# Four accumulator banks for the pooling matmuls and a reordered start of the FFN down projection

A Trainium2 kernel in raw Bass, reviewed for correctness before it was run.

## The reference

~~~python
import jax
import jax.numpy as jnp
from jax import lax
import numpy as np
D_MODEL = 2048
BATCH = 1
SEQ = 256
DEPTH = 2
N_EVEN = (DEPTH + 1) // 2
N_ODD = DEPTH // 2
FOX_HEADS = 8
FOX_HEAD_DIM = 128
FOX_WIDTH = FOX_HEADS * FOX_HEAD_DIM
Q_BLOCK = 128
RWKV_HEAD_DIM = 64
RWKV_WIDTH = D_MODEL - FOX_WIDTH
RWKV_HEADS = RWKV_WIDTH // RWKV_HEAD_DIM
DECAY_RANK = 96
ICLR_RANK = 96
GATE_RANK = 256
GN_EPS = 64e-5
FOX_COLS = 3 * FOX_WIDTH + FOX_HEADS
RWKV_COLS = 3 * RWKV_WIDTH + DECAY_RANK + ICLR_RANK + GATE_RANK
IN_COLS = FOX_COLS + RWKV_COLS
POOL_WINDOWS = (2, 4, 8, 16)
POOL_GROUPS = len(POOL_WINDOWS)
POOL_GROUP_DIM = D_MODEL // POOL_GROUPS
D_FF = 5632
CONV_WIDTH = 3
RMS_EPS = 1e-6
kernel_name = 'fox_rwkv7_pool_hybrid'
def rmsnorm(x, g):
    xf = x.astype(jnp.float32)
    y = xf * lax.rsqrt(jnp.mean(xf * xf, axis=-1, keepdims=True) + RMS_EPS)
    return (y * g.astype(jnp.float32)).astype(x.dtype)
def token_shift(x):
    return jnp.pad(x, ((0, 0), (1, 0), (0, 0)))[:, :-1]
def forgetting_attention(q, k, v, log_f):
    B, S, H, Dh = q.shape
    nb = S // Q_BLOCK
    c = jnp.cumsum(log_f, axis=1)
    c_keys = c.transpose(0, 2, 1)
    q_blocks = q.reshape(B, nb, Q_BLOCK, H, Dh).transpose(1, 0, 3, 2, 4)
    c_blocks = c.reshape(B, nb, Q_BLOCK, H).transpose(1, 0, 3, 2)
    k_pos = jnp.arange(S)
    scale = Dh ** -0.5
    def one_block(args):
        i, q_i, c_i = args
        s = jnp.einsum('bhqd,bkhd->bhqk', q_i, k, preferred_element_type=jnp.float32) * scale
        s = s + (c_i[..., :, None] - c_keys[..., None, :])
        q_pos = i * Q_BLOCK + jnp.arange(Q_BLOCK)
        causal = k_pos[None, :] <= q_pos[:, None]
        s = jnp.where(causal, s, -jnp.inf)
        p = jax.nn.softmax(s, axis=-1)
        return jnp.einsum('bhqk,bkhd->bqhd', p.astype(v.dtype), v)
    out = lax.map(one_block, (jnp.arange(nb), q_blocks, c_blocks))
    return out.transpose(1, 0, 2, 3, 4).reshape(B, S, H * Dh)
def rwkv7_scan(r, log_w, k, v, a, kk):
    B, S, H, N = r.shape
    def step(state, inp):
        r_t, lw_t, k_t, v_t, a_t, kk_t = inp
        s_kk = jnp.einsum('bhvk,bhk->bhv', state, kk_t)
        state = (state * jnp.exp(lw_t)[:, :, None, :]
                 - s_kk[..., None] * (kk_t * a_t)[:, :, None, :]
                 + v_t[..., None] * k_t[:, :, None, :])
        y_t = jnp.einsum('bhvk,bhk->bhv', state, r_t)
        return state, y_t
    xs = tuple(t.transpose(1, 0, 2, 3) for t in (r, log_w, k, v, a, kk))
    state0 = jnp.zeros((B, H, N, N), jnp.float32)
    _, y = lax.scan(step, state0, xs)
    return y.transpose(1, 0, 2, 3)
def fox_rwkv_layer(x, norm_g, w_in, b_f, shift_mu, w0, w_decay_up, a0, w_iclr_up,
                   w_gate_up, k_k, k_a, r_k, gn_w, gn_b, w_out):
    B, S, _ = x.shape
    f32 = jnp.float32
    h = rmsnorm(x, norm_g)
    p = h @ w_in
    fa = p[..., :FOX_COLS]
    rw = p[..., FOX_COLS:].astype(f32)
    q, k, v, f_logit = jnp.split(fa, [FOX_WIDTH, 2 * FOX_WIDTH, 3 * FOX_WIDTH], axis=-1)
    log_f = jax.nn.log_sigmoid(f_logit.astype(f32) + b_f.astype(f32))
    hs = (B, S, FOX_HEADS, FOX_HEAD_DIM)
    o_a = forgetting_attention(q.reshape(hs), k.reshape(hs), v.reshape(hs), log_f)
    rw = rw + (token_shift(rw) - rw) * shift_mu.astype(f32)
    r, kb, vb, wd, ad, gd = jnp.split(
        rw, [RWKV_WIDTH, 2 * RWKV_WIDTH, 3 * RWKV_WIDTH,
             3 * RWKV_WIDTH + DECAY_RANK, 3 * RWKV_WIDTH + DECAY_RANK + ICLR_RANK], axis=-1)
    log_w = -jnp.exp(-jax.nn.softplus(-(w0.astype(f32) + jnp.tanh(wd) @ w_decay_up.astype(f32))) - 0.5)
    a = jax.nn.sigmoid(a0.astype(f32) + ad @ w_iclr_up.astype(f32))
    g = jax.nn.sigmoid(gd) @ w_gate_up.astype(f32)
    hr = (B, S, RWKV_HEADS, RWKV_HEAD_DIM)
    kk = (kb * k_k.astype(f32)).reshape(hr)
    kk = kk / jnp.maximum(jnp.sqrt(jnp.sum(kk * kk, axis=-1, keepdims=True)), 1e-12)
    kb = kb * (1.0 + (a - 1.0) * k_a.astype(f32))
    r_h, k_h, v_h = r.reshape(hr), kb.reshape(hr), vb.reshape(hr)
    y = rwkv7_scan(r_h, log_w.reshape(hr), k_h, v_h, a.reshape(hr), kk)
    mu = jnp.mean(y, axis=-1, keepdims=True)
    var = jnp.mean(jnp.square(y - mu), axis=-1, keepdims=True)
    y = ((y - mu) * lax.rsqrt(var + GN_EPS) * gn_w.astype(f32).reshape(RWKV_HEADS, RWKV_HEAD_DIM)
         + gn_b.astype(f32).reshape(RWKV_HEADS, RWKV_HEAD_DIM))
    y = y + jnp.sum(r_h * k_h * r_k.astype(f32), axis=-1, keepdims=True) * v_h
    o_b = (y.reshape(B, S, RWKV_WIDTH) * g).astype(x.dtype)
    mixed = jnp.concatenate([o_a.astype(x.dtype), o_b], axis=-1)
    return x + mixed @ w_out
def pool_layer(x, norm_g, w_pool, pool_scale):
    B, S, D = x.shape
    h = rmsnorm(x, norm_g).astype(jnp.float32).reshape(B, S, POOL_GROUPS, POOL_GROUP_DIM)
    cs = jnp.pad(jnp.cumsum(h, axis=1), ((0, 0), (1, 0), (0, 0), (0, 0)))
    t = jnp.arange(S)
    win = jnp.array(POOL_WINDOWS, dtype=jnp.int32)
    lo = jnp.maximum(t[:, None] + 1 - win[None, :], 0)
    grp = jnp.arange(POOL_GROUPS)[None, :]
    window_sum = cs[:, 1:] - cs[:, lo, grp]
    count = jnp.minimum(t[:, None] + 1, win[None, :]).astype(jnp.float32)
    pooled = window_sum / count[None, :, :, None] - h
    y = jnp.einsum('bsgc,gcd->bsgd', pooled.astype(x.dtype), w_pool).reshape(B, S, D)
    return x + y * pool_scale
def conv_ffn(x, norm_g, w_up, conv_w, conv_b, w_down):
    h = rmsnorm(x, norm_g)
    u = h @ w_up
    C = u.shape[-1]
    u = lax.conv_general_dilated(
        u, conv_w[:, None, :].astype(u.dtype), window_strides=(1,),
        padding=[(CONV_WIDTH - 1, 0)], dimension_numbers=('NWC', 'WIO', 'NWC'),
        feature_group_count=C) + conv_b
    gate, val = jnp.split(u, 2, axis=-1)
    return x + (jax.nn.silu(gate) * val) @ w_down
def setup_inputs(seed: int = 0) -> dict:
    key = jax.random.key(seed)
    ks = iter(jax.random.split(key, 32))
    f32 = jnp.float32
    def nrm(shape, scale):
        return jax.random.normal(next(ks), shape, f32) * scale
    def uni(shape, lo, hi):
        return jax.random.uniform(next(ks), shape, f32, lo, hi)
    E, O, L, D = N_EVEN, N_ODD, DEPTH, D_MODEL
    return {
        'x': nrm((BATCH, SEQ, D), 1.0),
        'mix_norm': 1.0 + nrm((E, D), 0.02),
        'w_in': nrm((E, D, IN_COLS), D ** -0.5),
        'b_f': uni((E, FOX_HEADS), 1.0, 6.0),
        'shift_mu': uni((E, RWKV_COLS), 0.0, 1.0),
        'w0': uni((E, RWKV_WIDTH), -6.0, -1.0),
        'w_decay_up': nrm((E, DECAY_RANK, RWKV_WIDTH), 0.1 * DECAY_RANK ** -0.5),
        'a0': nrm((E, RWKV_WIDTH), 0.1),
        'w_iclr_up': nrm((E, ICLR_RANK, RWKV_WIDTH), ICLR_RANK ** -0.5),
        'w_gate_up': nrm((E, GATE_RANK, RWKV_WIDTH), GATE_RANK ** -0.5),
        'k_k': 0.85 + nrm((E, RWKV_WIDTH), 0.02),
        'k_a': 1.0 + nrm((E, RWKV_WIDTH), 0.02),
        'r_k': nrm((E, RWKV_HEADS, RWKV_HEAD_DIM), 0.1),
        'gn_w': 1.0 + nrm((E, RWKV_WIDTH), 0.02),
        'gn_b': nrm((E, RWKV_WIDTH), 0.02),
        'w_out': nrm((E, D, D), D ** -0.5),
        'pool_norm': 1.0 + nrm((O, D), 0.02),
        'w_pool': nrm((O, POOL_GROUPS, POOL_GROUP_DIM, POOL_GROUP_DIM), POOL_GROUP_DIM ** -0.5),
        'pool_scale': uni((O, D), 0.5, 1.0),
        'ffn_norm': 1.0 + nrm((L, D), 0.02),
        'w_ffn_up': nrm((L, D, 2 * D_FF), D ** -0.5),
        'conv_w': nrm((L, CONV_WIDTH, 2 * D_FF), CONV_WIDTH ** -0.5),
        'conv_b': nrm((L, 2 * D_FF), 0.02),
        'w_ffn_down': nrm((L, D_FF, D), D_FF ** -0.5),
        'final_norm': 1.0 + nrm((D,), 0.02),
    }
def reference(x, mix_norm, w_in, b_f, shift_mu, w0, w_decay_up, a0, w_iclr_up, w_gate_up,
              k_k, k_a, r_k, gn_w, gn_b, w_out, pool_norm, w_pool, pool_scale,
              ffn_norm, w_ffn_up, conv_w, conv_b, w_ffn_down, final_norm):
    e = 0
    o = 0
    for layer in range(DEPTH):
        if layer % 2 == 0:
            x = fox_rwkv_layer(x, mix_norm[e], w_in[e], b_f[e], shift_mu[e], w0[e],
                               w_decay_up[e], a0[e], w_iclr_up[e], w_gate_up[e],
                               k_k[e], k_a[e], r_k[e], gn_w[e], gn_b[e], w_out[e])
            e += 1
        else:
            x = pool_layer(x, pool_norm[o], w_pool[o], pool_scale[o])
            o += 1
        x = conv_ffn(x, ffn_norm[layer], w_ffn_up[layer], conv_w[layer], conv_b[layer],
                     w_ffn_down[layer])
    return rmsnorm(x, final_norm)
_drawn_inputs = setup_inputs
def setup_inputs(seed=0):
    import zlib
    import numpy as np
    out = dict(_drawn_inputs(seed))
    spreads = {}
    factors = {'mix_norm': 3.088,
     'w_decay_up': 37.473,
     'a0': 3.545,
     'k_k': 64.0,
     'k_a': 6.352,
     'gn_w': 51.752,
     'gn_b': 59.472,
     'pool_norm': 46.256,
     'ffn_norm': 11.438,
     'conv_b': 11.661,
     'final_norm': 8.057}
    for name, (base, spread) in spreads.items():
        noise = np.random.default_rng([zlib.crc32(name.encode()), seed]).standard_normal(out[name].shape)
        drawn = base * np.exp(spread * noise) if base else spread * noise
        out[name] = jnp.asarray(drawn.astype(out[name].dtype))
    for name, factor in factors.items():
        out[name] = (out[name] * factor).astype(out[name].dtype)
    return out
~~~

## The kernel before

This version passed the check below.

Parts that the change does not touch are left out, as marked.

~~~python
from contextlib import ExitStack, contextmanager
import concourse.bass as bass
from concourse import mybir
F32 = mybir.dt.float32
F32R = mybir.dt.float32r
U8 = mybir.dt.uint8
ALU = mybir.AluOpType
ACT = mybir.ActivationFunctionType
AX = mybir.AxisListType
P = 128
T = 256
D = 2048
DC = D // P
HEADS = 8
PAIRS = 8
LORA = 96
D_FF = 5632
QUARTERS = 4
FC = D_FF // P // QUARTERS
RMS_EPS = 1e-6
GN_EPS = 64e-5
EXP_HALF = 0.6065306597126334
ATT_SCALE = P ** -0.5
SLOTS = 4
UA = 8 * P
UB = FC * P
LEVELS = 6
MU_R, MU_K, MU_V, W0, A0, K_K, K_A, R_K, GN_W, GN_B = range(10)
ONE_LOW, ONE_UP, IDENT, HEAD_BLOCKS, CAUSAL, MASKS = 6, 7, 8, 9, 10, 11
TILES = 6
G_LOW, G_IN, G_OUT = 2, PAIRS * TILES // 2, DC // 2
MIX_ORDER = (*range(PAIRS - 1), *range(PAIRS, PAIRS + HEADS), PAIRS - 1)
G_UP, G_DOWN, G_POOL = FC, DC // SLOTS, 2
G_QUARTER = G_UP + G_DOWN
FIRST_IN = G_LOW
FIRST_OUT = FIRST_IN + G_IN
FIRST_FFN0 = FIRST_OUT + G_OUT
FIRST_POOL = FIRST_FFN0 + QUARTERS * G_QUARTER
FIRST_FFN1 = FIRST_POOL + G_POOL
FIRST_FFN = (FIRST_FFN0, FIRST_FFN1)
R_QUARTER = 2 * G_UP + 4 * G_DOWN
R_OUT = 2 * FIRST_OUT
R_FFN0 = R_OUT + 2 * DC
R_POOL = R_FFN0 + QUARTERS * R_QUARTER
R_FFN = (R_FFN0, R_POOL + DC)
SECOND_OUT = FIRST_OUT + G_OUT // 2
class Chain:
# ... lines 48 to 60 left out
    def loop(self, count, per, start=0):
        base = self.base + self.k
        with self.eng.Fori(start, count) as i:
            self.base, self.k = per * i + (base - per * start), 0
            yield i
# ... lines 66 to 71 left out
def trunk(nc, x_in, gains, wa, wb, mix_p, mu0, b_f, lora, conv_p, pool_p, mats, inv_count, out):
    with ExitStack() as ctx:
        def sb(name, shape, dt=F32):
            return ctx.enter_context(nc.sbuf_tensor(name, shape, dt))
        def sem(name):
            return ctx.enter_context(nc.semaphore(name))
        x = sb("x", [P, DC, T])
        scope = ExitStack()
        def shared(name, shape, dt=F32):
            return scope.enter_context(nc.sbuf_tensor(name, shape, dt))
        pooled = shared("pooled", [P, DC, 16 + T])
        scope.close()
        h = sb("h", [P, DC, 2 * T], F32R)
        w_raw = sb("w_raw", [P, SLOTS, UB])
        w_hi = sb("w_hi", [P, SLOTS, UB], F32R)
        w_lo = sb("w_lo", [P, SLOTS, UB], F32R)
        gain = sb("gain", [P, 5, DC])
        mixp = sb("mixp", [P, PAIRS, 10])
        mu_low = sb("mu_low", [P, 4])
        bf = sb("bf", [P, 1])
        convp = sb("convp", [P, 2 * 2 * FC * QUARTERS, 4])
        poolp = sb("poolp", [P, DC])
        mask = sb("mask", [P, 2, 3 * P], U8)
# ... lines 95 to 102 left out
        forget = sb("forget", [P, 2, T])
        mixed = sb("mixed", [P, PAIRS + HEADS, T])
        prob = w_raw[:, 0, UA:UA + 3 * P]
        prob_t = w_raw[:, 1, UA:UA + 3 * P]
        v_tok = w_raw[:, 2, UA:UA + 2 * P]
        row_stats = w_raw[:, 3, UA:UA + 4]
        row_max, row_sum = row_stats[:, 0:2], row_stats[:, 2:4]
        low = shared("low", [P, 4, T])
        lora_w = shared("lora_w", [P, 2, P])
        gate_w = shared("gate_w", [P, 2, P])
        qkv = shared("qkv", [P, 3, T])
        forget_sel = shared("forget_sel", [P, T])
        rkv = shared("rkv", [P, 3, T])
        gate = shared("gate", [P, T])
        iclr = shared("iclr", [P, T])
        log_w = shared("log_w", [P, T])
        kk = shared("kk", [P, T])
        kn = shared("kn", [P, T])
        rs = shared("rs", [P, T])
        cum = shared("cum", [P, 2, P + 1])
        neg_mid = shared("neg_mid", [P, 2])
        dec = shared("dec", [P, 2, P + 1])
        inv_dec = shared("inv_dec", [P, 2, P + 1])
        kr = shared("kr", [P, 2, 2 * P])
        kinv = shared("kinv", [P, 2, P])
        binv = shared("binv", [P, 2, P])
        tok = shared("tok", [P, 4, P])
        akr = shared("akr", [P, 4, 2 * P])
        abr = shared("abr", [P, 4, 2 * P])
        al = shared("al", [P, 4, P])
        inv = shared("inv", [P, 2, 4, P])
        off = shared("off", [P, 4, P])
        w1 = shared("w1", [P, 4, P])
        ru = shared("ru", [P, 2, P])
        state = shared("state", [P, P])
        state_scale = shared("state_scale", [P, 1])
        y = shared("y", [P, T])
        y_sq = shared("y_sq", [P, T])
        var = shared("var", [P, T])
        scope.close()
        h_next = sb("h_next", [P, DC, 2 * T], F32R)
        scope.close()
        u_t = sb("u_t", [P, 4, T])
        invc = sb("invc", [P, 4, T])
        win = sb("win", [P, 2, 16 + T])
        win_b = sb("win_b", [P, 2, 16 + T])
        sq_by = sb("sq_by", [P, 2, T])
        acc = [ctx.enter_context(nc.psum_tensor(f"acc{b}", [P, 512], F32)) for b in range(2)]
        aux = ctx.enter_context(nc.psum_tensor("aux", [P, 6, 512], F32))
        params_landed = sem("params_landed")
        gain_landed = sem("gain_landed")
        x_landed = [sem(f"x_landed{q}") for q in range(4)]
        w_landed = [sem(f"w_landed{s}") for s in range(SLOTS)]
        names = {}
        def S(name):
            if name not in names:
                names[name] = sem(name)
            return names[name]
        hi_ready, lo_ready, units_done = S("hi_ready"), S("lo_ready"), S("units_done")
        acc_free = S("acc_free")
        x_done = S("x_chunks_final")
        def mat_b(k, n):
            return mat[:, k:k + 1, :].to_broadcast([P, n, P])
        block = ctx.enter_context(nc.Block())
        @block.sync
        def _(sp):
            sp.dma_start(gain[:], gains).then_inc(gain_landed, 16)
            for s in range(SLOTS):
                quarter = slice(4 * s, 4 * s + 4)
                sp.dma_start(x[:, quarter], x_in[:, quarter]).then_inc(x_landed[s], 16)
                sp.dma_start(w_raw[:, s, 0:UA], wa[s]).then_inc(w_landed[s], 16)
            for dst, src in ((mixp, mix_p), (mu_low, mu0), (bf, b_f), (mat, mats), (convp, conv_p),
                             (poolp, pool_p)):
                sp.dma_start(dst[:], src).then_inc(params_landed, 16)
            def load(w, first, g, n, cols):
                with sp.Fori(0, n) as i:
                    for s in range(SLOTS):
                        sp.wait_ge(lo_ready, 4 * i + (4 * g + s - 3))
                        src = w[bass.ds(4 * i + (4 * first + s), 1)].rearrange("o p c -> (o p) c")
                        sp.dma_start(w_raw[:, s, 0:cols], src).then_inc(w_landed[s], 16)
            load(wa, 1, 1, FIRST_FFN0 - 1, UA)
            sp.wait_ge(S("mixed_ready"), PAIRS + HEADS)
            sp.dma_start(invc[:], inv_count).then_inc(S("counts_landed"), 16)
            g, a, b = FIRST_FFN0, FIRST_FFN0, 0
            for layer in range(2):
                for q in range(QUARTERS):
                    load(wa, a, g, G_UP, UA)
                    load(wb, b, g + G_UP, G_DOWN, UB)
                    g, a, b = g + G_QUARTER, a + G_UP, b + G_DOWN
                if layer == 0:
                    load(wa, a, g, G_POOL, UA)
                    g, a = g + G_POOL, a + G_POOL
            for c in range(0, DC, 4):
                sp.wait_ge(S("out_ready"), c + 4)
                sp.dma_start(out[:, c:c + 4], x[:, c:c + 4]).then_inc(S("out_stored"), 16)
            sp.wait_ge(S("out_stored"), 16 * DC // 4)
        @block.gpsimd
        def _(pool):
# ... lines 201 to 205 left out
            def norm(n, k):
# ... lines 207 to 209 left out
                pool.wait_ge(S("sum_cleared"), k + 1)
                with pool.Fori(0, DC) as c:
                    pool.wait_ge(x_done, c + (DC * (n - 1) + 1))
                    nc.gpsimd.tensor_tensor(sq[:], chunk(x, c), chunk(x, c), ALU.mult).then_inc(S("squared"), 1)
# ... lines 214 to 216 left out
            for c in range(DC):
# ... lines 218 to 221 left out
                nc.gpsimd.tensor_tensor(sq_by[:, c % 2], x[:, c], x[:, c], ALU.mult).then_inc(S("squares_ready"), 1)
            with pool.Fori(0, PAIRS) as j:
                pool.wait_ge(S("al_masked"), 2 * j + 2)
                for lv in range(LEVELS):
# ... lines 226 to 234 left out
            for c in range(DC // 2, DC):
                pool.wait_ge(acc_free, R_POOL + c - DC // 2 + 3)
                windows(nc.gpsimd, own, c, c // 4, win_b, pooled, invc)
                pool.sem_inc(S("pooled_ready"), 1)
            norm(4, 2)
        @block.scalar
        def _(act):
# ... lines 242 to 251 left out
            def next_h(which, c, n):
                act.wait_ge(x_done, n)
                nc.scalar.activation(chunk(h_next, c), chunk(x, c), ACT.Identity,
                                     scale=gain[:, which, bass.ds(c, 1)]).then_inc(S("h_hi_ready"), 1)
            def squares(c):
# ... lines 257 to 261 left out
            act.wait_ge(gain_landed, 16)
            for s in range(SLOTS):
                act.wait_ge(x_landed[s], 16)
                for c in range(4 * s, 4 * s + 4):
# ... lines 266 to 282 left out
            def unit_hi(i, u):
                hi(TILES // 2 * i + (FIRST_IN + u // SLOTS), u % SLOTS, UA)
            def low_rank(i):
                par = lambda k: mixp[:, bass.ds(i, 1), k]
# ... lines 287 to 307 left out
            def out_hi(*units):
                for u in units:
                    hi(FIRST_OUT + u // SLOTS, u % SLOTS, UA)
            def mixed_hi(*places):
                for k in places:
# ... lines 313 to 421 left out
            body(0, False, True)
            with act.Fori(1, PAIRS) as i:
                body(i, True, True)
            body(PAIRS, True, False)
# ... lines 426 to 430 left out
            out_hi(15)
            with act.Fori(0, G_OUT // 2) as i:
                for s in range(SLOTS):
                    hi(i + SECOND_OUT, s, UA)
                    next_h(2, 4 * i + s, 4 * i + (s + 1))
# ... lines 436 to 438 left out
            def tap(n, conv, e):
                act.wait_ge(acc_free, n + e + 3)
                par = lambda k: convp[:, bass.ds(conv + e, 1), k]
                nc.scalar.activation(u_t[:, e], e_pad[:, e, 2:], ACT.Identity, scale=par(2), bias=par(3)) \
                    .then_inc(S("tap_ready"), 1)
            def up_pair(g, n, pair, c, conv, cols, first=False, last=False):
                hi(g, 0, cols)
                if not first:
                    feature_hi(pair - 1, c - 1)
                hi(g, 1, cols)
# ... lines 449 to 451 left out
                nc.scalar.activation(u_t[:, 2], u_t[:, 0], ACT.Tanh, scale=0.5).then_inc(S("tanh_ready"), 1)
                if not last:
                    hi(g, 3, cols)
                tap(n, conv, 1)
                if last:
                    feature_hi(pair, c)
                    hi(g, 3, cols)
            for layer in range(2):
                g0, n0, p0 = FIRST_FFN[layer], R_FFN[layer], layer * QUARTERS * G_UP
                for q in range(QUARTERS):
                    if q == 0:
                        root(1 + 2 * layer)
                    up_pair(g0, n0, p0, 0, 2 * p0, UA, first=True)
                    with act.Fori(1, G_UP - 1) as i:
                        up_pair(i + g0, 2 * i + n0, i + p0, i, 2 * i + 2 * p0, UA)
                    last = G_UP - 1
                    up_pair(g0 + last, n0 + 2 * last, p0 + last, last, 2 * (p0 + last), UB, last=True)
                    to_pool = layer == 0 and q == QUARTERS - 1
                    def down_unit(i, s, cols):
                        if cols:
                            hi(i + (g0 + G_UP), s, cols)
                        if to_pool:
                            next_h(1, 4 * i + s, 4 * i + (DC + s + 1))
                    with act.Fori(0, G_DOWN - 1) as i:
                        for s in range(SLOTS):
                            down_unit(i, s, UB)
                    for s in range(SLOTS):
                        down_unit(G_DOWN - 1, s, None if layer == 1 and q == QUARTERS - 1 else UA)
                    g0, n0, p0 = g0 + G_QUARTER, n0 + R_QUARTER, p0 + G_UP
                if layer == 0:
                    hi(FIRST_POOL, 0, UA)
                    root(2)
                    for u in range(1, 4 * G_POOL):
                        hi(FIRST_POOL + u // 4, u % 4, UA)
                    for c in range(DC):
                        next_h(3, c, 2 * DC + c + 1)
# ... lines 488 to 490 left out
        def _(dve):
            own = Chain(dve, S("dve_own"))
            tt, ts, stt = nc.vector.tensor_tensor, nc.vector.tensor_scalar, nc.vector.scalar_tensor_tensor
            dve.sem_inc(acc_free, 2)
            def lo(g, s, cols):
                dve.wait_ge(hi_ready, 4 * g + (s + 5))
                tt(w_lo[:, s, 0:cols], w_raw[:, s, 0:cols], w_hi[:, s, 0:cols].bitcast(F32), ALU.subtract) \
                    .then_inc(lo_ready, 1)
            def read_result(bank, n, done, read):
                dve.wait_ge(units_done, done)
                read(acc[bank][:, 0:T]).then_inc(acc_free, 1)
                dve.wait_ge(acc_free, n + 3)
            def times_rstd(dst):
                return lambda result: tt(dst, result, rstd[:], ALU.mult)
            def scaled_result(b, bank, n):
                read_result(bank, n, 2 * n + 2, times_rstd(e_pad[:, b, 2:]))
            def shifted(dst, b, mu, rows=P):
                e, before = e_pad[0:rows, b, 2:], e_pad[0:rows, b, 1:1 + T]
                own.link(tt(tmp[0:rows], before, e, ALU.subtract))
                return stt(out=dst, in0=tmp[0:rows], scalar=mu, in1=e, op0=ALU.mult, op1=ALU.add)
            def split(dst, c, src):
                own.link(nc.vector.tensor_copy(chunk(dst, c), src))
                return tt(chunk(dst, c, T, 2 * T), src, chunk(dst, c).bitcast(F32), ALU.subtract)
            def next_h(which, c, n, h=h_next):
                dve.wait_ge(S("h_hi_ready"), n)
                stt(out=chunk(h, c, T, 2 * T), in0=chunk(x, c), scalar=gain[:, which, bass.ds(c, 1)],
# ... lines 517 to 523 left out
            dve.wait_ge(gain_landed, 16)
            for s in range(SLOTS):
                dve.wait_ge(x_landed[s], 16)
                for c in range(4 * s, 4 * s + 4):
# ... lines 528 to 562 left out
            def unit_lo(i, u):
                lo(TILES // 2 * i + (FIRST_IN + u // SLOTS), u % SLOTS, UA)
            def rwkv_result(i, t):
                scaled_result(t % 2, t % 2, TILES * i + (2 * FIRST_IN + t))
                own.link(shifted(rkv[:, t], t % 2, mixp[:, bass.ds(i, 1), MU_R + t]))
            def fox_result(i, t):
                n = TILES * i + (2 * FIRST_IN + t)
                read_result(t % 2, n, 2 * n + 2, times_rstd(qkv[:, t - 3]))
            r, k, v = rkv[:, 0], rkv[:, 1], rkv[:, 2]
            halves = lambda t: t.rearrange("p (a b) -> p a b", a=2)
# ... lines 573 to 661 left out
            def scores(n):
                dve.wait_ge(S("scores_ps"), n + 1)
                first = own.mark(tt(prob[:, 0:P], aux[:, 1, 0:P], mat[:, CAUSAL], ALU.add))
                own.mark(nc.vector.tensor_copy(prob[:, P:2 * P], aux[:, 1, P:2 * P]))
                second = own.mark(tt(prob[:, 2 * P:], aux[:, 1, 2 * P:3 * P], mat[:, CAUSAL], ALU.add))
                own.done(first)
                own.mark(nc.vector.tensor_reduce(row_max[:, 0:1], prob[:, 0:P], AX.X, ALU.max))
                own.done(second)
# ... lines 670 to 679 left out
            def add_to_x(c, bank, n, done, final):
                dve.wait_ge(units_done, done)
                ins = tt(chunk(x, c), chunk(x, c), acc[bank][:, 0:T], ALU.add)
                if final is None:
                    ins.then_inc(acc_free, 1)
                else:
                    ins.then_inc(x_done, 1)
                    dve.wait_ge(x_done, final)
                    dve.sem_inc(acc_free, 1)
            def out_unit(*units):
                for u in units:
                    add_to_x(u, u % 2, R_OUT + u, 4 * FIRST_OUT + u + 1, None)
                    lo(FIRST_OUT + u // SLOTS, u % SLOTS, UA)
            def mixed_lo(*places):
                for k in places:
# ... lines 695 to 789 left out
            body(0, False, True)
            with own.loop(PAIRS, 26, start=1) as i:
                body(i, True, True)
            body(PAIRS, True, False)
            mixed_lo(15)
            out_unit(15)
            with own.loop(G_OUT // 2, 0) as i:
                for s in range(SLOTS):
                    add_to_x(4 * i + s, s % 2, 4 * i + (R_OUT + DC + s), 4 * i + (4 * SECOND_OUT + s + 1),
                             4 * i + (s + 1))
# ... lines 800 to 805 left out
            def scaled(g, e, n):
                read_result(e, n, 4 * g + (2 * e + 2), times_rstd(e_pad[:, e, 2:]))
            def up_pair(g, n, pair, c, conv, cols, first=False, last=False):
                if not first:
                    rest_taps(pair - 1, conv - 2)
                lo(g, 0, cols)
                if not first:
                    rest_product(pair - 1)
                scaled(g, 0, n)
                if not first:
                    rest_lo(pair - 1, c - 1)
                lo(g, 1, cols)
# ... lines 818 to 821 left out
                scaled(g, 1, n + 1)
                if last:
                    rest_taps(pair, conv)
                    rest_product(pair)
# ... lines 826 to 828 left out
                dve.wait_ge(S("tap_ready"), 2 * pair + 2)
                t = own.mark(taps(conv, 1, 1))
                dve.wait_ge(S("tanh_ready"), pair + 1)
                own.mark(stt(out=u_t[:, 2], in0=u_t[:, 2], scalar=1.0, in1=u_t[:, 0], op0=ALU.add, op1=ALU.mult))
                own.done(t)
                own.value = own.mark(taps(conv, 1, 0))
            def rest_product(pair):
                own.done(own.value)
                stt(out=u_t[:, 3], in0=u_t[:, 2], scalar=0.5, in1=u_t[:, 1], op0=ALU.mult, op1=ALU.mult) \
                    .then_inc(S("product_ready"), 1)
            def rest_lo(pair, c):
                dve.wait_ge(S("feature_hi_ready"), pair + 1)
                tt(chunk(h, c, T, 2 * T), u_t[:, 3], chunk(h, c).bitcast(F32), ALU.subtract) \
                    .then_inc(S("features_ready"), 1)
            for layer in range(2):
                dve.wait_ge(S("rstd_ready"), 2 + 2 * layer)
                g0, n0, p0 = FIRST_FFN[layer], R_FFN[layer], layer * QUARTERS * G_UP
                for q in range(QUARTERS):
                    final = q == QUARTERS - 1
                    last = G_UP - 1
                    up_pair(g0, n0, p0, 0, 2 * p0, UA, first=True)
                    with own.loop(last, 4, start=1) as i:
                        up_pair(i + g0, 2 * i + n0, i + p0, i, 2 * i + 2 * p0, UA)
                    up_pair(g0 + last, n0 + 2 * last, p0 + last, last, 2 * (p0 + last), UB, last=True)
                    g1, n1 = g0 + G_UP, n0 + 2 * G_UP
                    def down_group(i, cols):
                        for s in range(SLOTS):
                            add_to_x(4 * i + s, s % 2, 4 * i + (n1 + s), 4 * i + (4 * g1 + s + 1),
                                     4 * i + (DC * (1 + 2 * layer) + s + 1) if final else None)
                            if cols:
                                lo(i + g1, s, cols)
                            if final and layer == 0:
                                next_h(1, 4 * i + s, 4 * i + (2 * DC + s + 1))
                    with dve.Fori(0, G_DOWN - 1) as i:
                        down_group(i, UB)
                    down_group(G_DOWN - 1, None if final and layer == 1 else UA)
                    g0, n0, p0 = g0 + G_QUARTER, n0 + R_QUARTER, p0 + G_UP
                mean_square(2 + 2 * layer)
                if layer == 0:
                    def prepared(c):
                        next_h(3, c, 3 * DC + c + 1)
                    zero = own.mark(nc.vector.memset(win[:, :, 0:16], 0.0))
                    nc.vector.memset(pooled[:, :, 0:16], 0.0).then_inc(S("pads_ready"), 1)
                    own.done(zero)
                    dve.wait_ge(S("counts_landed"), 16)
                    for u, first in enumerate(POOL_CHUNKS):
                        for r in range(2):
                            read_result(r, R_POOL + 2 * u + r, 4 * FIRST_POOL + u + 1,
                                        times_rstd(pooled[:, first + r, 16:]))
                        lo(FIRST_POOL + u // 4, u % 4, UA)
                    for c in range(DC):
                        if c < DC // 2:
                            windows(nc.vector, own, c, c // 4, win, pooled, invc)
                        else:
                            dve.wait_ge(S("pooled_ready"), c - DC // 2 + 1)
                        stt(out=x[:, c], in0=pooled[:, c, 16:], scalar=poolp[:, c:c + 1], in1=x[:, c],
                            op0=ALU.mult, op1=ALU.add).then_inc(x_done, 1)
                        if c:
                            prepared(c - 1)
                    prepared(DC - 1)
                    mean_square(3)
            dve.wait_ge(S("rstd_ready"), 5)
            for c in range(DC):
                stt(out=x[:, c], in0=x[:, c], scalar=gain[:, 4, c:c + 1], in1=rstd[:], op0=ALU.mult,
                    op1=ALU.mult).then_inc(S("out_ready"), 1)
        @block.tensor
        def _(pe):
            mm = nc.tensor.matmul
            def block_product(bank, s, b, rhs, start, stop):
                cols = slice(b * P, b * P + P)
                mm(acc[bank][:, 0:T], w_hi[:, s, cols], rhs[:, 0:T], start=start, stop=False, skip_group_check=True)
                mm(acc[bank][:, 0:T], w_hi[:, s, cols], rhs[:, T:2 * T], start=False, stop=False,
                   skip_group_check=True)
                return mm(acc[bank][:, 0:T], w_lo[:, s, cols], rhs[:, 0:T], start=False, stop=stop,
                          skip_group_check=True)
            def tile(g, e, bank, n, src, ready, count, between=None, each=None):
                pe.wait_ge(acc_free, n + 1)
                for half in range(2):
                    s = 2 * e + half
                    pe.wait_ge(lo_ready, 4 * g + (s + 1))
                    if each is None:
                        pe.wait_ge(ready, count - (8 if half == 0 else 1))
                    for b in range(8):
                        c = 8 * half + b
                        if c == DC - 1 or each is not None:
                            pe.wait_ge(ready, count - (DC - 1 - c))
                        ins = block_product(bank, s, b, src[:, c], c == 0, c == DC - 1)
                        if b == 7:
                            ins.then_inc(units_done, 1)
                        if each is not None:
                            each(c)
                    if half == 0 and between is not None:
                        square_sum(*between)
            def square_sum(n, k):
                pe.wait_ge(S("summed"), DC * (k + 1))
# ... lines 924 to 933 left out
            heads = [slice(64 * hd, 64 * hd + 64) for hd in range(2)]
            def part(i, t, first, last, load=True):
                if not load:
                    return
                g, e = TILES // 2 * i + (FIRST_IN + t // 2), t % 2
                if first == 0:
                    pe.wait_ge(acc_free, TILES * i + (2 * FIRST_IN + t + 1))
                for c in range(first, last):
                    if c % 8 == 0:
                        pe.wait_ge(lo_ready, 4 * g + (2 * e + c // 8 + 1))
                    ins = block_product(e, 2 * e + c // 8, c % 8, h[:, c], c == 0, c == DC - 1)
                    if c % 8 == 7:
                        ins.then_inc(units_done, 1)
# ... lines 947 to 1051 left out
            def attended(n):
# ... lines 1053 to 1055 left out
                mm(aux[:, 1, P:T], v_tok[:, P:2 * P], prob_t[:, 2 * P:3 * P], start=False, stop=True) \
                    .then_inc(S("attn_ps"), 1)
            def out_blocks(first, last):
                for k in range(first, last):
                    u, b = k // 8, k % 8
                    if b == 0:
                        pe.wait_ge(acc_free, R_OUT + u + 1)
                        pe.wait_ge(lo_ready, 4 * FIRST_OUT + u + 1)
                        pe.wait_ge(S("mixed_ready"), 8)
                    ins = block_product(u % 2, u % SLOTS, b, h[:, b], b == 0, b == 7)
                    if b == 7:
                        ins.then_inc(units_done, 1)
# ... lines 1068 to 1131 left out
                part(i, 5, 4, 8, load)
                if out_too:
                    out_blocks(106, 112)
                if mix:
                    mean_and_gate(j)
                part(i, 5, 8, 11, load)
                if out_too:
                    out_blocks(112, 118)
                if mix:
                    square_mean(j)
                if load:
                    turned(i)
                part(i, 5, 11, 16, load)
                if out_too:
                    out_blocks(118, 128)
            pe.wait_ge(params_landed, 16 * N_PARAMS)
            body(0, False, True)
            with pe.Fori(1, PAIRS) as i:
                body(i, True, True)
            body(PAIRS, True, False)
            with pe.Fori(0, G_OUT // 2) as i:
                for s in range(SLOTS):
                    pe.wait_ge(acc_free, 4 * i + (R_OUT + DC + s + 1))
                    pe.wait_ge(lo_ready, 4 * i + (4 * SECOND_OUT + s + 1))
                    pe.wait_ge(S("mixed_ready"), DC - 1)
                    for b in range(8):
                        if b == 7:
                            pe.wait_ge(S("mixed_ready"), DC)
                        ins = block_product(s % 2, s, b, h[:, 8 + b], b == 0, b == 7)
                    ins.then_inc(units_done, 1)
            for layer in range(2):
                g0, n0, f0 = FIRST_FFN[layer], R_FFN[layer], layer * QUARTERS * G_UP
                for q in range(QUARTERS):
                    def up(i, between=None, each=None):
                        for e in range(2):
                            tile(i + g0, e, e, 2 * i + (n0 + e), h_next, S("h_ready"), DC * (2 * layer + 2),
                                 between if e == 0 else None, each if e == 0 else None)
                    if q == 0:
                        if layer == 0:
                            up(0, between=(1, 0))
                        else:
                            up(0, each=lambda c: add_square(DC + c))
                        with pe.Fori(1, G_UP) as i:
                            up(i)
                    else:
                        with pe.Fori(0, G_UP) as i:
                            up(i)
                    with pe.Fori(0, G_DOWN) as i:
                        for s in range(SLOTS):
                            pe.wait_ge(acc_free, 4 * i + (n0 + 2 * G_UP + s + 1))
                            pe.wait_ge(lo_ready, 4 * i + (4 * (g0 + G_UP) + s + 1))
                            pe.wait_ge(S("features_ready"), f0 + G_UP - 1)
                            for b in range(FC):
                                if b == FC - 1:
                                    pe.wait_ge(S("features_ready"), f0 + G_UP)
                                ins = block_product(s % 2, s, b, h[:, b], b == 0, b == FC - 1)
                            ins.then_inc(units_done, 1)
                    g0, n0, f0 = g0 + G_QUARTER, n0 + R_QUARTER, f0 + G_UP
                if layer == 1:
                    square_sum(4, 2)
                else:
                    for u, out_chunk in enumerate(POOL_CHUNKS):
                        s, first = u % SLOTS, out_chunk // 4 * 4
                        pe.wait_ge(lo_ready, 4 * FIRST_POOL + u + 1)
                        pe.wait_ge(S("h_ready"), 2 * DC + first + 4)
                        for r in range(2):
                            pe.wait_ge(acc_free, R_POOL + 2 * u + r + 1)
                            for b in range(4):
                                ins = block_product(r, s, 4 * r + b, h_next[:, first + b], b == 0, b == 3)
                        ins.then_inc(units_done, 1)
                        if u == 0:
                            square_sum(2, 1)
N_CONSTS, N_PARAMS = 7, 6
POOL_CHUNKS = (8, 10, 12, 14, 0, 2, 4, 6)
def windows(eng, own, c, g, win, pooled, invc):
    tt = eng.tensor_tensor
    src = pooled[:, c]
    for k in range(g + 1):
        dst = win[:, k % 2]
        own.link(tt(dst[:, 16:], src[:, 16:16 + T], src[:, 16 - 2 ** k:16 - 2 ** k + T], ALU.add))
        src = dst
    own.link(tt(src[:, 16:], src[:, 16:], invc[:, g], ALU.mult))
    own.link(tt(pooled[:, c, 16:], src[:, 16:], pooled[:, c, 16:], ALU.subtract))
def _tables():
    import numpy as np
    row, col = np.arange(P)[:, None], np.arange(P)[None, :]
    low = lambda b: (row // (2 * b) == col // (2 * b)) & (row // b % 2 == 1) & (col // b % 2 == 0)
    mats = [low(2 ** (lv + 1)) for lv in range(LEVELS)] + [low(1), low(1).T, row == col, row // 64 == col // 64]
    mats += [np.where(row >= col, 0, -1e30), row < col, row <= col, row > col]
    mats = np.stack([m.astype(np.float32) for m in mats], 1)
    t = np.arange(T)
    count = np.stack([(1 / np.minimum(t + 1, w)).astype(np.float32) for w in (2, 4, 8, 16)])
    return mats, np.broadcast_to(count, (P, 4, T)).copy()
def _layouts(a):
    import numpy as np
    f = {k: np.asarray(v) for k, v in a.items()}
    cols = lambda v: np.ascontiguousarray(v.reshape(-1, P).T)
    def halves(w):
        m = w.shape[1] // P
        return w.reshape(2, 8, P, m, P).transpose(3, 0, 2, 1, 4).reshape(2 * m, P, UA)
    def pad(v, n=P):
        return np.concatenate([v, np.zeros(v.shape[:-1] + (n - v.shape[-1],), v.dtype)], -1)
    W = HEADS * P
    fox, rw = 3 * W + HEADS, 3 * W
    w_in, mu = f["w_in"][0], f["shift_mu"][0]
    wd, ad, gd = fox + rw, fox + rw + LORA, fox + rw + 2 * LORA
    order = [pad(np.concatenate([w_in[:, ad:ad + LORA], w_in[:, 3 * W:fox]], 1)), pad(w_in[:, wd:wd + LORA]),
             w_in[:, gd:]]
    for j in range(PAIRS):
        order += [w_in[:, first + k * W + j * P:first + k * W + j * P + P] for first in (fox, 0) for k in range(3)]
    w_out = np.concatenate([f["w_out"][0][W:], f["w_out"][0][:W]], 0)
    pool = f["w_pool"][0].reshape(4, 4, P, 2, 2, P).transpose(0, 3, 2, 4, 1, 5).reshape(8, P, UA)
    pool = np.concatenate([pool[c // 2:c // 2 + 1] for c in POOL_CHUNKS], 0)
    ups = [halves(w.reshape(D, 2, D_FF // P, P).transpose(0, 2, 1, 3).reshape(D, 2 * D_FF)) for w in f["w_ffn_up"]]
    outs = halves(w_out.reshape(DC, P, D)[list(MIX_ORDER)].reshape(D, D))
    wa = np.concatenate([halves(np.concatenate(order, 1)), outs[0::2], outs[1::2], ups[0], pool, ups[1]], 0)
    wb = np.concatenate([w.reshape(QUARTERS, FC, P, DC, P).transpose(0, 3, 2, 1, 4).reshape(QUARTERS * DC, P, UB)
                         for w in f["w_ffn_down"]], 0)
    mix = np.stack([cols(v) for v in (mu[0:W], mu[W:2 * W], mu[2 * W:3 * W], f["w0"][0], f["a0"][0], f["k_k"][0],
# ... lines 1251 to 1268 left out
def kernel(**inputs):
    import concourse.bacc as _bacc
    from concourse.bass_utils import run_bass_kernel_spmd as _run
    nc = _bacc.Bacc("TRN2", target_bir_lowering=False, num_devices=1)
    arrays = _layouts(inputs)
    args = {k: nc.dram_tensor(f"{k}_dram", v.shape, mybir.dt.from_np(v.dtype), kind="ExternalInput").ap()
            for k, v in arrays.items()}
    out = nc.dram_tensor("out_dram", (P, DC, T), F32, kind="ExternalOutput").ap()
# ... lines 1277 to 1280 left out
~~~

## The change

The pooling matmuls get two more PSUM accumulators, borrowed from the first two banks of `aux`, so the tensor engine can run four results ahead of the vector engine instead of two. At the start of each down projection, the first two units run all blocks but the last before either needs the final feature chunk. The tensor engine thus has more work to do while the last features are still being finished. The counts on `acc_free` are shifted to match the deeper rotation.

~~~diff
--- before.py
+++ after.py
@@ -146,10 +146,10 @@
         invc = sb("invc", [P, 4, T])
         win = sb("win", [P, 2, 16 + T])
         win_b = sb("win_b", [P, 2, 16 + T])
         sq_by = sb("sq_by", [P, 2, T])
-        acc = [ctx.enter_context(nc.psum_tensor(f"acc{b}", [P, 512], F32)) for b in range(2)]
         aux = ctx.enter_context(nc.psum_tensor("aux", [P, 6, 512], F32))
+        acc = [ctx.enter_context(nc.psum_tensor(f"acc{b}", [P, 512], F32)) for b in range(2)] + [aux[:, 0], aux[:, 1]]
         params_landed = sem("params_landed")
         gain_landed = sem("gain_landed")
         x_landed = [sem(f"x_landed{q}") for q in range(4)]
         w_landed = [sem(f"w_landed{s}") for s in range(SLOTS)]
@@ -872,9 +872,9 @@
                     own.done(zero)
                     dve.wait_ge(S("counts_landed"), 16)
                     for u, first in enumerate(POOL_CHUNKS):
                         for r in range(2):
-                            read_result(r, R_POOL + 2 * u + r, 4 * FIRST_POOL + u + 1,
+                            read_result(2 * (u % 2) + r, R_POOL + 2 * u + r, 4 * FIRST_POOL + u + 1,
                                         times_rstd(pooled[:, first + r, 16:]))
                         lo(FIRST_POOL + u // 4, u % 4, UA)
                     for c in range(DC):
                         if c < DC // 2:
@@ -1175,18 +1175,27 @@
                             up(i)
                     else:
                         with pe.Fori(0, G_UP) as i:
                             up(i)
-                    with pe.Fori(0, G_DOWN) as i:
-                        for s in range(SLOTS):
+                    def down_unit(i, s, first, last):
+                        if first == 0:
                             pe.wait_ge(acc_free, 4 * i + (n0 + 2 * G_UP + s + 1))
                             pe.wait_ge(lo_ready, 4 * i + (4 * (g0 + G_UP) + s + 1))
                             pe.wait_ge(S("features_ready"), f0 + G_UP - 1)
-                            for b in range(FC):
-                                if b == FC - 1:
-                                    pe.wait_ge(S("features_ready"), f0 + G_UP)
-                                ins = block_product(s % 2, s, b, h[:, b], b == 0, b == FC - 1)
+                        if last == FC:
+                            pe.wait_ge(S("features_ready"), f0 + G_UP)
+                        for b in range(first, last):
+                            ins = block_product(s % 2, s, b, h[:, b], b == 0, b == FC - 1)
+                        if last == FC:
                             ins.then_inc(units_done, 1)
+                    for first, last in ((0, FC - 1), (FC - 1, FC)):
+                        for s in range(2):
+                            down_unit(0, s, first, last)
+                    for s in range(2, SLOTS):
+                        down_unit(0, s, 0, FC)
+                    with pe.Fori(1, G_DOWN) as i:
+                        for s in range(SLOTS):
+                            down_unit(i, s, 0, FC)
                     g0, n0, f0 = g0 + G_QUARTER, n0 + R_QUARTER, f0 + G_UP
                 if layer == 1:
                     square_sum(4, 2)
                 else:
@@ -1194,11 +1203,11 @@
                         s, first = u % SLOTS, out_chunk // 4 * 4
                         pe.wait_ge(lo_ready, 4 * FIRST_POOL + u + 1)
                         pe.wait_ge(S("h_ready"), 2 * DC + first + 4)
                         for r in range(2):
-                            pe.wait_ge(acc_free, R_POOL + 2 * u + r + 1)
+                            pe.wait_ge(acc_free, R_POOL + 2 * u + r - 1)
                             for b in range(4):
-                                ins = block_product(r, s, 4 * r + b, h_next[:, first + b], b == 0, b == 3)
+                                ins = block_product(2 * (u % 2) + r, s, 4 * r + b, h_next[:, first + b], b == 0, b == 3)
                         ins.then_inc(units_done, 1)
                         if u == 0:
                             square_sum(2, 1)
 N_CONSTS, N_PARAMS = 7, 6
~~~

## The check

The check is the build for the chip, then a run in the instruction-level simulator with its race detector on. The run must end, and the outputs must be finite and agree with the reference within bounds. The ways it can end:

A. it passes
B. a data race: two accesses to the same memory (SBUF, PSUM or DRAM) that nothing orders, a PSUM bank conflict among them
C. a semaphore race: a wait that different increments can meet, or an increment or clear that is not ordered with a wait and can change what the wait sees
D. deadlock or hang: instructions wait on each other for ever, whether the build finds the cycle, the simulator stops, or the run times out
E. NaN or inf turns up in an output or on the way
F. wrong values: finite, but they differ from the reference by more than the check allows
G. a read of memory that was never written or still holds another tile's data, or an access out of bounds
H. the build refuses the kernel: no space, an operand or instruction that the hardware rules do not allow, or a check of the builder such as low-precision accumulation
I. the chip stops the program with an error

## The review, before the run

**What `acc_free` means.** It starts at 2 (`dve.sem_inc(acc_free, 2)`) and gains one per result read. `read_result` confirms this by waiting for `n + 3` after reading result n. A wait for `n + 1` therefore proves that results up to n-2 have been read, which suits two alternating banks. The new pool wait, `R_POOL + 2 * u + r - 1`, is n-1 and proves only results up to n-4. That suits four banks once the rotation is running.

**Steady state of the pool.** Result n = R_POOL+2u+r uses bank `2 * (u % 2) + r`.
- u=2, r=0 reuses bank 0 from n-4 = R_POOL. The wait for R_POOL+3 proves that read, so this is safe. Later units follow the same pattern.
- u=1 takes banks 2 and 3, which no earlier accumulator result used.

**Entry to the pool (least trust).** u=0 takes banks 0 and 1, and their previous users are not n-4. They are the last down results of layer 0, which use `s % 2`:
- chunk 14 is result R_POOL-2 in bank 0;
- chunk 15 is result R_POOL-1 in bank 1.

For u=0, r=0 the wait is `acc_free >= R_POOL - 1`, which means R_POOL-3 reads and proves results only up to R_POOL-4 (chunk 12). For r=1 it is `>= R_POOL`, which proves chunk 13. The old waits, R_POOL+1 and R_POOL+2, proved chunks 14 and 15.

Other waits that might order the two:
- The chunk 15 down unit waits for `acc_free >= R_POOL`, which proves chunk 13 only.
- `lo_ready >= 4 * FIRST_POOL + 1` is met by `lo(FIRST_POOL - 1, 0, UA)`. The vector engine issues that after `add_to_x` of chunk 12 and before those of 13 to 15.
- `h_ready >= 2 * DC + first + 4` has first = 8, because `POOL_CHUNKS` begins with 8. It needs `next_h` through chunk 11.
- `square_sum(2, 1)` waits on `summed`, but runs only after both halves of u=0.

Nothing orders the vector engine's read `tt(chunk(x, c), chunk(x, c), acc[bank][:, 0:T], ALU.add)` of chunks 14 and 15 before the `start=True` matmuls of u=0. In likely timing chunk 14 is read while chunk 15 is computed, so values may come out right. The order still rests on speed, and a race detector should report it. The Trainium skill's PSUM page also makes an overlapping matmul write and vector read of one bank and quadrant an error that the hardware does not arbitrate. Starting u=0 on banks 2 and 3 would have fitted the n-1 wait.

**Borrowed `aux` banks.** Attention uses `aux[:, 1]`, and that ends well before the pool, behind `mixed_ready`. The bank used by `square_sum` is in lines left out. If it were bank 0 or 1, u=1 would conflict with the read for `root(2)`. This is a lesser doubt of the same kind.

**Return to two banks.** The first FFN1 tile is n = R_POOL+16 and waits for n+1, which proves results through R_POOL+14. Its bank 0 was last used by R_POOL+12. Safe.

**Down reordering.** Units 0 and 1 accumulate in separate banks, so each `start` clears only its own bank's bits. `units_done` still rises once for s=0 and then once for s=1. Both units' first parts wait on their own `acc_free` and `lo_ready` counts. Those follow from `scaled(g, 1, n + 1)` and `lo(g, 1, cols)`, neither of which needs a down unit. No cycle appears. `Fori(1, G_DOWN)` covers i = 1..3 with unchanged affine counts.

**Space and operands.** `aux` takes six banks and the two `acc` tensors take two, eight in all. `aux[:, 0]` sliced to T = 256 fp32 columns stays inside one bank, and the vector read has only one PSUM input. Numerics are unchanged, with the same blocks in the same order.

**GpSimd.** Its `acc_free` wait, `R_POOL + c - DC // 2 + 3`, still matches the vector reads of chunks 8 to 15.

Chances: A 8%, B 84%, C 2%, D 1%, E 1%, F 2%, G 1%, H 1%, I 0%.

Forecast: B

## The result

The version failed with a data race.

~~~text
PsumBankConflict: PSUM bank conflict (core 0): PE WRITE(acc0) and the earlier DVE READ(acc0) both use PSUM bank 6, partitions 0-31, and nothing orders them: the earlier instruction is DVE instruction #1524 and engine PE is only synchronized with DVE instructions through #1521. Two engines may not access one 2048-byte PSUM bank within the same 32-partition quadrant at the same time, reads included and whether or not their bytes overlap (here partitions 0-127 on DVE and 0-127 on PE): the bank is one single-ported RAM per partition and the hardware does not arbitrate. On trn2 the NEFF runs to completion and NRT reports TRAINIUM_NC_ERROR_TYPE_PSUM_COLLISION (NRT_EXEC_COMPLETED_WITH_ERR, code 1004), a colliding read can return corrupted data and a colliding Activation or DVE write is mostly dropped; measured for every pairing of a PE write, an Activation read or write and a DVE read or write in one block, clean across quadrants and across banks. Order the two with a semaphore wait, or put them on different banks. (neuron-cc's scheduler fences such pairs, in a pass concourse does not run; Tile serializes the accesses to each PSUM bank.)
Prior Instruction I-5513 : DVE TensorTensor wait:S[units_done]>=375 out=[dt.float32@x_set+3584:[[4096, 128], [1, 256]]] in=[dt.float32@x_set+3584:[[4096, 128], [1, 256]], dt.float32@acc0_set:[[512, 128], [1, 256]]] op=AluOpType.add  update:S[x_chunks_final]++1
Current Instruction I-10651 :  PE Matmult wait:S[acc_free]>=235 out=[dt.float32@acc0_set:[[512, 128], [1, 256]]] in=[dt.float32r@h_next_set+4096:[[8192, 128], [1, 256]], dt.float32r@w_hi_set:[[5632, 128], [1, 128]]] start_tensor_calc=True stop_tensor_calc=False tile_size=(128, 128) tile_position=(0, 0) 
~~~

## The repair

A later version passed the same check. Against the failing version:

~~~diff
--- before.py
+++ after.py
@@ -1198,19 +1198,19 @@
                     g0, n0, f0 = g0 + G_QUARTER, n0 + R_QUARTER, f0 + G_UP
                 if layer == 1:
                     square_sum(4, 2)
                 else:
                     for u, out_chunk in enumerate(POOL_CHUNKS):
                         s, first = u % SLOTS, out_chunk // 4 * 4
                         pe.wait_ge(lo_ready, 4 * FIRST_POOL + u + 1)
                         pe.wait_ge(S("h_ready"), 2 * DC + first + 4)
                         for r in range(2):
-                            pe.wait_ge(acc_free, R_POOL + 2 * u + r - 1)
+                            pe.wait_ge(acc_free, R_POOL + 2 * u + r + (1 if u == 0 else -1))
                             for b in range(4):
                                 ins = block_product(2 * (u % 2) + r, s, 4 * r + b, h_next[:, first + b], b == 0, b == 3)
                         ins.then_inc(units_done, 1)
                         if u == 0:
                             square_sum(2, 1)
 N_CONSTS, N_PARAMS = 7, 6
 POOL_CHUNKS = (8, 10, 12, 14, 0, 2, 4, 6)
 def windows(eng, own, c, g, win, pooled, invc):
     tt = eng.tensor_tensor
~~~

## Why

The fault is the relaxed wait in the pool loop on the tensor engine, read with the bank choice two lines below it, which leaves unit u=0 on banks 0 and 1:

`pe.wait_ge(acc_free, R_POOL + 2 * u + r - 1)`
`ins = block_product(2 * (u % 2) + r, s, 4 * r + b, h_next[:, first + b], b == 0, b == 3)`

The counter `acc_free` starts at 2, so the wait for n-1 on result n proves that results up to n-4 have been read. That fits four rotating banks, but the four-bank rotation only begins at the pool. Just before it, the down projection still alternates two banks (`s % 2`), and unit u=0 starts again on banks 0 and 1. Their previous users are results n-2, not n-4.

The numbers:
- FIRST_OUT is 26, FIRST_FFN0 is 34 and R_FFN0 is 52 + 32 = 84. R_QUARTER is 22 + 16 = 38, so R_POOL is 84 + 4·38 = 236.
- For u=0, r=0 the wait is for 235. The message shows exactly `wait:S[acc_free]>=235`, with the moving operand at `h_next_set+4096`. That is chunk 8 (8·512), the first chunk of the first pool unit.
- The vector instruction writes `x_set+3584`, which is chunk 14 (14·256). It waits for `units_done` 375. In the last quarter g1 is 90, so chunk 12+s waits for 4·90 + 12 + s + 1, and 375 gives s=2.
- Chunk 14 is result 234, read from bank 0, that is, `acc0`. Proving that it was read needs `acc_free` at 237.

The wait for 235 adds nothing. The chunk 15 down unit had already waited for 220 + 12 + 3 + 1 = 236, which proves the read of chunk 13. The other waits ahead of the matmul do not reach chunk 14: `lo_ready` at 377 is met by the residual step after chunk 12, and `h_ready` at 44 concerns chunk 11 of `h_next`. The tool's "only synchronized with DVE instructions through #1521", with the read at #1524, fits an order that stops at chunk 13.

The same arithmetic leaves r=1 unordered: its wait for 236 proves chunk 13, while chunk 15 in bank 1 needs 238. The message shown names the r=0 pair alone, so that half does not appear in it.

The repair changes one line: the offset becomes `(1 if u == 0 else -1)`. Unit u=0 then waits for 237 and 238, which proves chunks 14 and 15 read. This is a cure. In the final quarter `add_to_x` waits on `x_done` for its own `tt` before `dve.sem_inc(acc_free, 1)`, so the count follows a completed read. From u=1 the n-1 wait is right: u=1 takes banks 2 and 3, and u=2 returns to bank 0 after the read of result n-4.

The split start of the down projection, the order in which `aux` and `acc` are allocated and the bank index in `read_result` are unchanged by the repair. They have no part in the fault. The allocation order only explains why `acc0` is bank 6: `aux` now takes banks 0 to 5.

The bank that `square_sum` writes is in lines left out. The repaired version passed with the same borrowed banks, so no conflict was found there.

## On a chip

It could do harm on a chip: the Trainium skill's PSUM page says a matmul write and a VectorE read on one bank and quadrant at the same time are not arbitrated, so the run ends with status 1004 and the read can return wrong data. If the matmul came first without an overlap, its `start=True` would overwrite a down result before it was added to `x`. Whether the two meet depends on timing, and nothing shown measures that on hardware.

## The review in hindsight

The review was right, in letter and in place. The deciding step was to check the start of the new rotation separately from its steady state: "u=0 takes banks 0 and 1, and their previous users are not n-4." It then turned the counts into chunks, finding that `acc_free >= R_POOL - 1` proves only chunk 12 where the old wait proved chunk 14.

It also looked for any other order, through the chunk 15 down unit's `acc_free` wait, `lo_ready`, `h_ready` and `summed`. It found none past chunk 13, which is what the tool's instruction numbers fit. The message names its r=0 case: chunk 14 against the first pool matmul.

One remark is thinner than the rest. "chunk 14 is read while chunk 15 is computed, so values may come out right" speaks of chunk 14 only. Chunk 15 has fewer matmuls behind it: the u=0, r=0 block products are the only ones between its last matmul and the first write to bank 1 again.

Its alternative, starting u=0 on banks 2 and 3, satisfies the `acc_free` counts on paper: u=1 would wait for 237 and 238 on banks 0 and 1. That was not run, and it too depends on which bank `square_sum` uses.

## What to carry to other kernels

When a rotation is deepened from two buffers to four, check the first trip on its own: the relaxed wait assumes that the buffer's last user was four results back, and the code before the loop may still use the old depth. For each buffer on entry, write down the result that last used it and the counter value that proves its read, and compare that with the wait as a number. On a semaphore that is not lowered or cleared in between, a wait whose value an earlier wait on the same engine has already reached orders nothing new.
